# A change to a kernel

A Trainium2 kernel in Tile. Each change is traced through the code before it is run; then its result is given, and at the end why.

## The inputs

From the reference program:

~~~python
D_MODEL = 1024
BATCH = 1
SEQ = 2048
DEPTH = 1
DEC_BATCH = 8
DEC_SEQ = 1
PAST_LEN = 16384
PAGE_SIZE = 128
H_A = 4
DK = D_MODEL // 8
DV = D_MODEL // 8
QK_DIM = H_A * DK
V_DIM = H_A * DV
QKV_DIM = 2 * QK_DIM + V_DIM
CONV_A = 4
DELTA_CHUNK = 64
H_B = 4
D_B = D_MODEL // 8
SGU_DIM = H_B * D_B
SGU_CHUNK = 128
OFF_Z = QKV_DIM
OFF_BETA = OFF_Z + V_DIM
OFF_ALPHA = OFF_BETA + H_A
OFF_U = OFF_ALPHA + H_A
OFF_VB = OFF_U + SGU_DIM
IN_DIM = OFF_VB + SGU_DIM
MIX_DIM = V_DIM + SGU_DIM
D_FF = ((8 * D_MODEL // 3 + 127) // 128) * 128
CONV_F = 3
N_MOD = 6
EPS = 1e-6
kernel_name = "hymba_gdn_chunkmlp_convffn_adaln_step"
_first_inputs = setup_inputs
_narrow_inputs = setup_inputs
~~~

The reference program's inputs, by name, type and shape:

~~~text
x_prompt: float32 [1, 2048, 1024]
x_sample: float32 [8, 1, 1024]
state_delta: float32 [1, 8, 4, 128, 128]
state_qkv_conv: float32 [1, 8, 3, 1536]
state_ffn_conv: float32 [1, 8, 2, 5632]
c_prompt: float32 [1, 1024]
c_sample: float32 [8, 1024]
w_mod: float32 [1, 1024, 6144]
b_mod: float32 [1, 6144]
norm1: float32 [1, 1024]
w_in: float32 [1, 1024, 3080]
conv_qkv: float32 [1, 4, 1536]
a_log: float32 [1, 4]
dt_bias: float32 [1, 4]
gdn_norm: float32 [1, 128]
sgu_norm: float32 [1, 4, 128]
w_sgu: float32 [1, 4, 128, 128]
b_sgu: float32 [1, 4, 128]
w_out: float32 [1, 1024, 1024]
norm2: float32 [1, 1024]
w_up: float32 [1, 1024, 5632]
conv_ffn_w: float32 [1, 3, 5632]
conv_ffn_b: float32 [1, 5632]
w_down: float32 [1, 2816, 1024]
final_norm: float32 [1024]
~~~

## The kernel

This version passes the check below. Parts that the changes do not touch are left out, as marked.

~~~python
from contextlib import ExitStack
from itertools import chain
import numpy as np
import concourse.bass as bass
import concourse.tile as tile
from concourse import mybir
F32 = mybir.dt.float32
F32R = mybir.dt.float32r
BF16 = mybir.dt.bfloat16
AF = mybir.ActivationFunctionType
ALU = mybir.AluOpType
PSUM = bass.MemoryType.PSUM
DRAM = bass.MemoryType.DRAM
D = 1024
KT = 8
NS = 8
T = 2048
COLS = NS + T
NSEG = 4
SEG = 512
DFF = 2816
FT = 22
EPS = 1e-6
BIG = 1e30
HW = NS + T // 2
VEC = {}
_o = 0
for _n, _w in (("norm1", 8), ("norm2", 8), ("final", 8), ("b_mod", 48), ("cqkv", 48),
               ("cffn", 132), ("cffb", 44), ("gdn", 1), ("sgun", 4)):
    VEC[_n] = (_o, _w)
    _o += _w
NVEC = _o
NROW = 4 + 4 + 512 + 4
def trunk(ctx, tc, A, O):
    nc = tc.nc
    V, S_, G, PE = nc.vector, nc.scalar, nc.gpsimd, nc.tensor
    def pool(stack, name, bufs=1, **kw):
        return stack.enter_context(tc.tile_pool(name=name, bufs=bufs, **kw))
# ... lines 39 to 44 left out
    def psg():
        return pg.tile([128, 512], F32, tag="g", name="g")
    def pst():
        return pt.tile([128, 512], F32, tag="t", name="t")
    def psc():
        return pc.tile([128, 512], F32, tag="c", name="c")
    ident = con.tile([128, 128], F32, name="ident")
    upper = con.tile([128, 128], F32, name="upper")
    ones = con.tile([128, 128], F32, name="ones")
    vec = con.tile([128, NVEC], F32, name="vec")
    mod = con.tile([128, 48, 9], F32, name="mod")
    s1 = con.tile([128, 8, 9], F32, name="s1")
    s2 = con.tile([128, 8, 9], F32, name="s2")
    epst = con.tile([128, 1], F32, name="epst")
    halo = con.tile([128, 12, 3], F32, name="halo")
    halof = con.tile([128, 44, 2], F32, name="halof")
    nc.scalar.dma_start(out=vec, in_=A["vec"])
    nc.scalar.dma_start(out=ident, in_=A["ident"])
    nc.scalar.dma_start(out=upper, in_=A["upper"])
    V.memset(ones, 1.0)
    V.memset(epst, EPS)
    G.memset(halo, 0.0)
    G.memset(halof, 0.0)
    def vc(name, i=0, n=1):
        o, _ = VEC[name]
        return vec[:, o + i:o + i + n]
    x1d = [[dr.tile([128, HW], F32, name=f"x1d{i}_{k}") for k in range(KT)] for i in range(2)]
    h2d = [[dr.tile([128, HW], F32, name=f"h2d{i}_{k}") for k in range(KT)] for i in range(2)]
    def sub_lo(out, a, hi, eng=None):
        (eng or V).tensor_tensor(out=out, in0=a, in1=hi.bitcast(F32), op=ALU.subtract)
    def split(out_h, out_l, a, eng=None):
        S_.activation(out=out_h, in_=a, func=AF.Copy)
        sub_lo(out_l, a, out_h, eng)
    def blocks(W):
        n = -(-W // 512)
        return [(i * (W // n), W // n) for i in range(n)]
    def gemm_steps(ps, w, mov, c0, n, order=None):
        ks = order or range(len(mov))
        for k in ks:
            wh, wl = w[k]
            mh, ml = mov[k]
            PE.matmul(ps[:, :n], wh, mh[:, c0:c0 + n], start=k == ks[0], stop=False)
            PE.matmul(ps[:, :n], wh, ml[:, c0:c0 + n], start=False, stop=False)
            PE.matmul(ps[:, :n], wl, mh[:, c0:c0 + n], start=False, stop=k == ks[-1])
            yield 3 * n / 2400
    def run(steps):
        for _ in steps:
            pass
    def gemm(*a):
        run(gemm_steps(*a))
    def weave(main, side):
        now = ready = 0.0
        with tc.manual_schedule(engines={mybir.EngineType.PE}):
            for dt in main:
                now += dt
                while side and ready <= now:
                    step = next(side, None)
                    if step is None:
                        side = None
                    else:
                        now += step[0]
                        ready = now + step[1]
            if side:
                run(side)
    wp = pool(ctx, "wp")
    v4 = lambda a: a.rearrange("p (t i) -> p t i", t=4)
    def wslab(src):
        raw = wp.tile([128, 1024], F32, tag="wr", name="wr", bufs=2)
        nc.sync.dma_start(out=raw, in_=src)
        return raw
    def weight(src, p=wp, t=""):
        raw = wslab(src)
        wh = p.tile([128, 1024], F32R, tag="wh" + t, name="wh", bufs=2)
        wl = p.tile([128, 1024], F32R, tag="wl" + t, name="wl", bufs=2)
        split(wh, wl, raw)
        return [(wh[:, k * 128:(k + 1) * 128], wl[:, k * 128:(k + 1) * 128]) for k in range(KT)]
    def rstd_of(out, ps, n, width):
        S_.activation(out=out[:, :n], in_=ps[:, :n], func=AF.Sqrt, scale=1.0 / width, bias=epst[:, 0:1])
        V.reciprocal(out=out[:, :n], in_=out[:, :n])
    st1 = ExitStack()
    stp = ExitStack()
    p1 = pool(stp, "p1", side="right", reuse_waits="tile")
    hp = pool(st1, "hp", bufs=8, reuse_waits="tile")
    pa = pool(st1, "pa", reuse_waits="tile")
    mp = pool(st1, "mp", bufs=8, reuse_waits="tile")
    def small(shape, tag, bufs=2):
        return p1.tile(list(shape), F32, tag=tag, name=tag, bufs=bufs)
    def nm():
        return p1.tile([128, 520], F32, tag="nm", name="nm", bufs=3)
    def cv():
        return p1.tile([128, 520], F32, tag="cv", name="cv", bufs=4)
    def lt():
        return pa.tile([128, 512], F32, tag="lt", name="lt", bufs=3)
    def sv(shape=(128, 1024)):
        return pa.tile(list(shape), F32, tag="sv", name="sv", bufs=3)
    def uvt():
        return p1.tile([128, 2, 520], F32, tag="uv", name="uv", bufs=2)
    def big(pl, tag, shape=(128, 16, 128)):
        return pl.tile(list(shape), F32, tag=tag, name=tag)
    wsT = p1.tile([128, 4, 128], F32, name="wsT")
    rows = p1.tile([128, NROW], F32, name="rows")
    maskneg = p1.tile([128, 128], F32, name="maskneg")
    nega = p1.tile([128, 4], F32, name="nega")
    wbah = p1.tile([128, 240], F32R, name="wbah")
    cact = p1.tile([128, 8, 32], F32, name="cact")
    raws = p1.tile([128, 12, 8], F32, name="raws")
    zs = p1.tile([128, 4, 8], F32, name="zs")
    us = p1.tile([128, 4, 8], F32, name="us")
    gvs = p1.tile([128, 4, 8], F32, name="gvs")
    dt_b, alog, bsg = rows[:, 0:4], rows[:, 4:8], rows[:, 8:520].rearrange("p (h i) -> p h i", h=4)
    w00 = rows[:, 520:524]
    nd = dr.tile([4, 16, 32, 32], F32, name="nd")
    td = dr.tile([4, 16, 32, 32], F32, name="td")
    def mod_group(b, slabs):
        ps = pm.tile([128, 512], F32, tag="m", name="m")
        for n in range(16):
            i2, k = divmod(n, KT)
            i = 0
            while i < 4:
                wm = next(slabs)
                w = min(wm.shape[1], 1024 - i * 256)
                c = b * 2048 + i2 * 1024 + i * 256
                nc.sync.dma_start(out=wm[:, 0:w], in_=A["w_mod"][k * 128:(k + 1) * 128, c:c + w])
                for j in range(w // 256):
                    PE.matmul(ps[32 * i:32 * i + 32, i2 * 256:i2 * 256 + 256], cact[:, k, :],
                              wm[:, j * 256:(j + 1) * 256], start=k == 0, stop=k == KT - 1,
                              tile_position=(0, 32 * i))
                    i += 1
            yield
        m = nm()
        S_.activation(out=m[:, 0:512], in_=ps, func=AF.Copy)
        tp = pst()
        for j in range(4):
            PE.transpose(tp[:, j * 128:(j + 1) * 128], m[:, j * 128:(j + 1) * 128], ident)
        for j in range(4):
            f0 = b * 16 + (j // 2) * 8 + j % 2
            V.tensor_tensor(out=mod[:, f0:f0 + 7:2, :],
                            in0=tp[:, j * 128:(j + 1) * 128].rearrange("p (i c) -> p i c", i=4)[:, :, 0:9],
                            in1=vc("b_mod", f0, 7)[:, 0:7:2].unsqueeze(2).to_broadcast([128, 4, 9]), op=ALU.add)
        yield
    def mp_slabs():
        while True:
            for tag in ("mh", "ml"):
                yield mp.tile([128, 520], F32, tag=tag, name="slab")[:, 0:512]
    def scale_of(out, sc, nrm):
        V.scalar_tensor_tensor(out=out, in0=mod[:, sc:sc + 8, :], scalar=1.0,
                               in1=vc(nrm, 0, 8).unsqueeze(2).to_broadcast([128, 8, 9]),
                               op0=ALU.add, op1=ALU.mult)
    def load_x(s):
        c0 = 0 if s == 0 else NS + SEG * s
        W = SEG + (NS if s == 0 else 0)
        x = []
        for k in range(0, KT, 2):
            t = pa.tile([128, 2, 520], F32, tag="kqx", name="x", bufs=4)
            nc.sync.dma_start(out=t[:, :, :W], in_=A["xT"][k * 128:(k + 2) * 128, c0:c0 + W].rearrange(
                "(k p) w -> p k w", p=128))
            x += [t[:, 0], t[:, 1]]
        return c0, W, x
    def norm_sum(x, W):
        acc = nm()
        for k in range(KT):
            if k == 0:
                S_.activation(out=acc[:, :W], in_=x[k][:, :W], func=AF.Square)
            else:
                sq = nm()
                S_.activation(out=sq[:, :W], in_=x[k][:, :W], func=AF.Square)
                G.tensor_tensor(out=acc[:, :W], in0=acc[:, :W], in1=sq[:, :W], op=ALU.add)
        rstd = nm()
        for c0, n in blocks(W):
            ps = psc()
            PE.matmul(ps[:, :n], ones, acc[:, c0:c0 + n], start=True, stop=True)
            rstd_of(rstd[:, c0:c0 + n], ps, n, D)
        return rstd
    def qkv_tile(ft, h, W, out=None):
        w = weight(A["w_in"][ft])
        off = W - SEG
        cr = cv()
        V.tensor_copy(out=cr[:, 0:3], in_=halo[:, ft, :])
        acc = cv()
        for c0, n in blocks(W):
            ps = psg()
            gemm(ps, w, h, c0, n)
            o = off if c0 == 0 else 0
            if o:
                V.tensor_copy(out=raws[:, ft, :], in_=ps[:, 0:o])
            d0 = c0 + o - off
            S_.activation(out=cr[:, 3 + d0:3 + d0 + n - o], in_=ps[:, o:n], func=AF.Copy)
            S_.activation(out=acc[:, d0:d0 + n - o], in_=ps[:, o:n], func=AF.Copy, scale=vc("cqkv", ft * 4 + 3))
        V.tensor_copy(out=halo[:, ft, :], in_=cr[:, SEG:SEG + 3])
        acc = acc[:, 0:SEG]
        for j in (2, 1, 0):
            V.scalar_tensor_tensor(out=acc, in0=cr[:, j:j + SEG], scalar=vc("cqkv", ft * 4 + j),
                                   in1=acc, op0=ALU.mult, op1=ALU.add)
        acc = v4(acc)
        out = acc if out is None else out
        S_.activation(out=out, in_=acc, func=AF.Silu)
        return out
    def ba_tile(s, h, W):
        off = W - SEG
        nt = 5 if s == 0 else 4
        raw = nm()
        for b0, n in blocks(W):
            ps = psg()
            for k in range(KT):
                for i in range(2):
                    PE.matmul(ps[:, :n], wbah[:, k * 16:k * 16 + 128], h[k][i][:, b0:b0 + n],
                              start=k == 0 and i == 0, stop=k == KT - 1 and i == 1)
            S_.activation(out=raw[0:32, b0:b0 + n], in_=ps[0:32, :n], func=AF.Copy)
        ps = pst()
        for t in range(nt):
            c = off + 128 * t if t < 4 else 0
            PE.transpose(ps[:, t * 32:t * 32 + 32], raw[0:32, c:c + 128], ident[0:32, 0:32])
        ba = small((128, 5, 16), "ba")
        V.tensor_copy(out=ba[:, :nt], in_=ps[:, :nt * 32].rearrange("p (t c) -> p t c", c=32)[:, :, 0:16])
        bt = ba.rearrange("p t c -> p c t")[:, :, 0:nt]
        beta, g, x, e = (small((128, 4, 5), n) for n in ("beta", "g", "gx", "ge"))
        N = slice(0, nt)
        bc = lambda a: a.unsqueeze(2).to_broadcast([128, 4, nt])
        V.tensor_tensor(out=beta[:, :, N], in0=bt[:, 0:4], in1=bt[:, 8:12], op=ALU.add)
        V.tensor_tensor(out=x[:, :, N], in0=bt[:, 4:8], in1=bt[:, 12:16], op=ALU.add)
        V.tensor_tensor(out=x[:, :, N], in0=x[:, :, N], in1=bc(dt_b), op=ALU.add)
        V.scalar_tensor_tensor(out=e[:, :, N], in0=x[:, :, N], scalar=-1.0, in1=x[:, :, N],
                               op0=ALU.mult, op1=ALU.max)
        S_.activation(out=e[:, :, N], in_=e[:, :, N], func=AF.Exp, scale=-1.0)
        S_.activation(out=beta[:, :, N], in_=beta[:, :, N], func=AF.Exp, scale=-1.0)
        S_.activation(out=e[:, :, N], in_=e[:, :, N], func=AF.Ln, bias=ones[:, 0:1])
        V.scalar_tensor_tensor(out=g[:, :, N], in0=x[:, :, N], scalar=0.0, in1=e[:, :, N],
                               op0=ALU.max, op1=ALU.add)
        V.tensor_tensor(out=g[:, :, N], in0=g[:, :, N], in1=bc(nega), op=ALU.mult)
        V.tensor_scalar(out=beta[:, :, N], in0=beta[:, :, N], scalar1=1.0, scalar2=None, op0=ALU.add)
        V.reciprocal(out=beta[:, :, N], in_=beta[:, :, N])
        ps = psc()
        PE.matmul(ps[:, 0:16], upper, g[:, :, 0:4], start=True, stop=True)
        PE.matmul(ps[:, 16:32], ones, g[:, :, 0:4], start=True, stop=True)
        gc = small((128, 32), "gc")
        V.tensor_copy(out=gc, in_=ps[:, 0:32])
        ed = small((128, 32), "ed")
        V.tensor_tensor(out=ed[:, 0:16], in0=gc[:, 16:32], in1=gc[:, 0:16], op=ALU.subtract)
        V.tensor_copy(out=ed[:, 16:32], in_=gc[:, 16:32])
        S_.activation(out=ed, in_=ed, func=AF.Exp)
        return beta, g, gc, ed
    def square_sum(src, out, tag):
        junk = p1.tile([128, 128], BF16, tag="jk" + tag, name="jk")
        S_.activation(out=junk, in_=src, func=AF.Square, accum_out=out)
    def k_head(hd, Z):
        kq, gc, ed, beta = Z["kq"][hd], Z["gc"], Z["ed"], Z["beta"]
        gb = psc()
        for t in range(4):
            u = hd * 4 + t
            PE.matmul(gb[:, t * 128:(t + 1) * 128], gc[:, u:u + 1].to_broadcast([128, 128]), ident,
                      start=True, stop=True)
        dm = Z["A"][:, hd * 4:hd * 4 + 4, :]
        for t in range(4):
# ... lines 298 to 300 left out
        S_.activation(out=dm, in_=dm, func=AF.Exp)
        S_.activation(out=Z["eg"][:, hd], in_=v4(gb), func=AF.Exp)
        tk = pst()
        for t in range(4):
            PE.transpose(tk[:, t * 128:(t + 1) * 128], kq[:, t, 0, :], ident)
        sk = Z["ssq"][:, 0, hd * 4:hd * 4 + 4]
        for t in range(4):
            square_sum(tk[:, t * 128:(t + 1) * 128], sk[:, t:t + 1], "k")
        c = Z["c"][:, hd * 4:hd * 4 + 4]
        cd = Z["cd"][:, hd * 4:hd * 4 + 4]
        V.tensor_scalar(out=c, in0=sk, scalar1=EPS, scalar2=None, op0=ALU.add)
        V.reciprocal(out=c, in_=c)
        V.tensor_tensor(out=c, in0=c, in1=beta[:, hd, 0:4], op=ALU.mult)
        V.tensor_tensor(out=cd, in0=c, in1=ed[:, hd * 4:hd * 4 + 4], op=ALU.mult)
        for t in range(4):
            S_.activation(out=Z["ktok"][:, t, hd, :], in_=tk[:, t * 128:(t + 1) * 128], func=AF.Copy,
                          scale=cd[:, t:t + 1])
        gr = psc()
        for t in range(4):
            PE.matmul(gr[:, t * 128:(t + 1) * 128], kq[:, t, 0, :], kq[:, t, 0, :], start=True, stop=True)
        for t in range(4):
            V.scalar_tensor_tensor(out=Z["N"][:, hd * 4 + t, :], in0=gr[:, t * 128:(t + 1) * 128],
                                   scalar=c[:, t:t + 1], in1=dm[:, t, :], op0=ALU.mult, op1=ALU.mult)
    def q_head(hd, Z):
        kq = Z["kq"][hd]
        tq = pst()
        for t in range(4):
            PE.transpose(tq[:, t * 128:(t + 1) * 128], kq[:, t, 1, :], ident)
        for t in range(4):
            square_sum(tq[:, t * 128:(t + 1) * 128], Z["ssq"][:, 1, hd * 4 + t:hd * 4 + t + 1], "q")
        gr = psc()
        for t in range(4):
            PE.matmul(gr[:, t * 128:(t + 1) * 128], kq[:, t, 0, :], kq[:, t, 1, :], start=True, stop=True)
        for t in range(4):
            u = hd * 4 + t
            V.scalar_tensor_tensor(out=Z["A"][:, u, :], in0=gr[:, t * 128:(t + 1) * 128],
                                   scalar=Z["c"][:, u:u + 1], in1=Z["A"][:, u, :], op0=ALU.mult, op1=ALU.mult)
        for t in range(4):
            G.tensor_tensor(out=kq[:, t], in0=kq[:, t],
                            in1=Z["eg"][:, hd, t:t + 1, :].to_broadcast([128, 2, 128]), op=ALU.mult)
    def v_head(hd, vf, Z):
        tv = pst()
        for t in range(4):
            PE.transpose(tv[:, t * 128:(t + 1) * 128], vf[:, t, :], ident)
        for t in range(4):
            S_.activation(out=Z["vtok"][:, t, hd, :], in_=tv[:, t * 128:(t + 1) * 128], func=AF.Copy,
                          scale=Z["rt"][:, hd * 4 + t:hd * 4 + t + 1])
    def solve_load(Z):
        for b in range(4):
            nc.scalar.dma_start(out=nd[b].rearrange("u j i -> j u i"),
                                in_=Z["N"][32 * b:32 * b + 32, :, 32 * b:32 * b + 32])
        NB, TB = sv((64, 32, 32)), sv((64, 32, 32))
        nc.scalar.dma_start(out=NB, in_=nd.rearrange("b u j i -> (b u) j i"))
        G.memset(TB, 0.0)
        G.memset(TB.rearrange("p i c -> p (i c)")[:, 0:1024:33], 1.0)
        Z["NB"], Z["TB"], Z["TP"] = NB, TB, pa.tile([64, 256], F32, tag="TP", name="TP")
    def solve_steps(Z, js):
        NB, TB, TP = Z["NB"], Z["TB"], Z["TP"]
        for j in js:
            r, w = 31 - j, j + 1
            tmp = TP[:, 0:r * w].rearrange("p (i c) -> p i c", i=r)
            V.tensor_tensor(out=tmp, in0=NB[:, j, j + 1:32].unsqueeze(2).to_broadcast([64, r, w]),
                            in1=TB[:, j:j + 1, 0:w].to_broadcast([64, r, w]), op=ALU.mult)
            V.tensor_tensor(out=TB[:, j + 1:32, 0:w], in0=TB[:, j + 1:32, 0:w], in1=tmp, op=ALU.subtract)
    def solve_merge(Z):
        N, TT = Z["N"], Z["TT"]
        u32 = lambda a: a.rearrange("p (u c) -> p u c", u=16)
        nc.scalar.dma_start(out=td.rearrange("b u i c -> (b u) i c"), in_=Z["TB"])
        Tn = lt()
# ... lines 370 to 372 left out
        V.transpose(out=tr, in_=Tn)
# ... lines 374 to 376 left out
        TA = sv((128, 16, 64))
        V.memset(TA[0:32, :, 32:64], 0.0)
        for b in range(2):
            V.tensor_copy(out=TA[32 * b:32 * b + 32, :, 32 * b:32 * b + 32], in_=Tn[32 * b:32 * b + 32])
        px = psc()
        for u in range(16):
            for b1 in (0, 2):
                r1, r2 = 32 * b1, 32 * b1 + 32
                PE.matmul(px[r2:r2 + 32, u * 32:u * 32 + 32], N[r1:r1 + 32, u, r2:r2 + 32], Tn[r1:r1 + 32, u, :],
                          start=True, stop=True, tile_position=(r1, r2))
        Xs = u32(lt())
        for b1 in (0, 2):
            r2 = 32 * b1 + 32
            V.tensor_copy(out=Xs[r2:r2 + 32], in_=u32(px)[r2:r2 + 32])
        py = psc()
        for u in range(16):
            for b1 in (0, 2):
                r1, r2 = 32 * b1, 32 * b1 + 32
                PE.matmul(py[r1:r1 + 32, u * 32:u * 32 + 32], Xs[r2:r2 + 32, u, :], TT[r2:r2 + 32, u, r2:r2 + 32],
                          start=True, stop=True, tile_position=(r2, r1))
            PE.matmul(py[32:64, u * 32:u * 32 + 32], TT[32:64, u, 32:64], Xs[32:64, u, :],
                      start=True, stop=True, tile_position=(32, 32))
        for b1 in (0, 2):
            r1, r2 = 32 * b1, 32 * b1 + 32
            V.tensor_scalar(out=TT[r1:r1 + 32, :, r2:r2 + 32], in0=u32(py)[r1:r1 + 32],
                            scalar1=-1.0, scalar2=None, op0=ALU.mult)
        V.tensor_scalar(out=TA[32:64, :, 0:32], in0=u32(py)[32:64], scalar1=-1.0, scalar2=None, op0=ALU.mult)
        X2 = sv((128, 16, 64))
        u64 = lambda a: a.rearrange("p (u c) -> p u c", u=8)
        for hf in range(2):
            px = psc()
            for u in range(8):
                v = hf * 8 + u
                PE.matmul(px[64:128, u * 64:u * 64 + 64], N[0:64, v, 64:128], TA[0:64, v, :],
                          start=True, stop=True, tile_position=(0, 64))
            V.tensor_copy(out=X2[64:128, hf * 8:hf * 8 + 8], in_=u64(px)[64:128])
            py = psc()
            for u in range(8):
                v = hf * 8 + u
                PE.matmul(py[0:64, u * 64:u * 64 + 64], X2[64:128, v, :], TT[64:128, v, 64:128],
                          start=True, stop=True, tile_position=(64, 0))
            V.tensor_scalar(out=TT[0:64, hf * 8:hf * 8 + 8, 64:128], in0=u64(py)[0:64],
                            scalar1=-1.0, scalar2=None, op0=ALU.mult)
    def scan(Z):
        kq, ed, so = Z["kq"], Z["ed"], Z["so"]
        hs = [slice(h * 128, (h + 1) * 128) for h in range(4)]
        for t in range(4):
            S = Z["S"]
            ps = psc()
            for h in range(4):
                PE.matmul(ps[:, hs[h]], kq[h][:, t, 0, :], S[:, hs[h]], start=True, stop=True)
            yield 0.87, 1.2
            vt = Z["vtok"][:, t].rearrange("p h i -> p (h i)")
            w = lt()
            V.tensor_tensor(out=w, in0=vt, in1=ps, op=ALU.subtract)
            ps = psc()
            for h in range(4):
                PE.matmul(ps[:, hs[h]], Z["TT"][:, h * 4 + t, :], w[:, hs[h]], start=True, stop=True)
# ... lines 435 to 440 left out
            S2 = pa.tile([128, 512], F32, tag="S", name="S", bufs=2)
# ... lines 442 to 455 left out
        q2 = small((128, 16), "q2")
        V.tensor_scalar(out=q2, in0=Z["ssq"][:, 1, :], scalar1=EPS, scalar2=128.0 * EPS, op0=ALU.add, op1=ALU.mult)
        f = small((128, 16), "f")
        V.scalar_tensor_tensor(out=f, in0=Z["so"], scalar=1.0 / 128, in1=q2, op0=ALU.mult, op1=ALU.add)
        S_.activation(out=f, in_=f, func=AF.Sqrt)
        V.reciprocal(out=f, in_=f)
# ... lines 462 to 466 left out
    def gdn_post(Z, z, W, mix):
        off = W - SEG
        o = Z["vtok"]
        for h in range(4):
            tp = pst()
            for t in range(4):
                PE.transpose(tp[:, t * 128:(t + 1) * 128], o[:, t, h, :], ident)
            V.scalar_tensor_tensor(out=z[:, h, :], in0=tp, scalar=vc("gdn"), in1=z[:, h, :],
                                   op0=ALU.mult, op1=ALU.mult)
            mh, ml = mix[h]
            split(mh[:, off:W], ml[:, off:W], z[:, h, :])
    def act_steps(i, hx, W, func, out, smp):
        w = weight(A["w_in"][i])
        off = W - SEG
        for c0, n in blocks(W):
            ps = psg()
            yield from gemm_steps(ps, w, hx, c0, n)
            o = off if c0 == 0 else 0
            if o:
                S_.activation(out=smp, in_=ps[:, 0:o], func=func)
            d0 = c0 + o - off
            S_.activation(out=out[:, d0:d0 + n - o], in_=ps[:, o:n], func=func)
    def act_tile(*a):
        run(act_steps(*a))
# ... lines 491 to 502 left out
        S_.activation(out=ss, in_=ss, func=AF.Sqrt, scale=1.0 / 128, bias=epst[:, 0:1])
        V.reciprocal(out=ss, in_=ss)
# ... lines 505 to 507 left out
        ps = pst()
        for t in range(4):
            PE.matmul(ps[:, t * 128:(t + 1) * 128], v[:, t * 128:(t + 1) * 128], wsT[:, h, :], start=True, stop=True)
        V.scalar_tensor_tensor(out=v4(v), in0=v4(ps), scalar=vc("sgun", h),
                               in1=bsg[:, h:h + 1, :].to_broadcast([128, 4, 128]), op0=ALU.mult, op1=ALU.add)
        G.tensor_tensor(out=v, in0=v, in1=u, op=ALU.mult)
        mh, ml = mix[4 + h]
        split(mh[:, off:W], ml[:, off:W], v)
    def out_proj(fts, c0, W, mix, x1):
        off = W - SEG
        for ft in fts:
# ... lines 519 to 531 left out
            nc.sync.dma_start(out=x1d[c0 // HW][ft][:, c0 % HW:c0 % HW + W], in_=x[:, :W])
    def modulate(x, W, rstd, sc, sh0):
        off = W - SEG
        for k in range(KT):
            h = x[k]
            G.tensor_tensor(out=h[:, :W], in0=h[:, :W], in1=rstd[:, :W], op=ALU.mult)
            V.tensor_scalar(out=h[:, off:W], in0=h[:, off:W], scalar1=sc[:, k, 0:1],
                            scalar2=mod[:, sh0 + k, 0:1], op0=ALU.mult, op1=ALU.add)
            if off:
                V.tensor_tensor(out=h[:, :off], in0=h[:, :off], in1=sc[:, k, 1:9], op=ALU.mult)
                V.tensor_tensor(out=h[:, :off], in0=h[:, :off], in1=mod[:, sh0 + k, 1:9], op=ALU.add)
            yield k, h
    def norm_h(x, W, rstd):
        out = []
        for k, h in modulate(x, W, rstd, s1, 0):
            hh = hp.tile([128, 520], F32R, tag="hh", name="hh")
            hl = hp.tile([128, 520], F32R, tag="hl", name="hl")
            split(hh[:, :W], hl[:, :W], h[:, :W])
            out.append((hh, hl))
        return out
    def norm_h2(x, c0, W):
        rstd = norm_sum(x, W)
        for k, h in modulate(x, W, rstd, s2, 24):
            nc.sync.dma_start(out=h2d[c0 // HW][k][:, c0 % HW:c0 % HW + W], in_=h[:, :W])
    sbuf = {}
    def sblk(n, w):
        if n not in sbuf:
            if not sbuf:
                sbuf["tile"], sbuf["next"] = sv(), 0
            sbuf[n] = sbuf["tile"][:, sbuf["next"]:sbuf["next"] + w]
            sbuf["next"] += w
        return sbuf[n]
    def s48(n):
        return sblk(n, 32).rearrange("p (h s) -> p h s", h=4)
# ... lines 566 to 570 left out
        V.tensor_copy(out=nq[:, :, 0:2, :], in_=stq[:, :, 1:3, :])
        V.tensor_copy(out=nq[:, :, 2, :], in_=raws)
# ... lines 573 to 578 left out
        V.tensor_tensor(out=skf, in0=raws, in1=bw(3), op=ALU.mult)
# ... lines 580 to 582 left out
        S_.activation(out=skf, in_=skf, func=AF.Silu)
        return sk
    def load_state(b):
        s0 = nm()[:, 0:512].rearrange("p (h v) -> p h v", h=4)
        nc.sync.dma_start(out=s0, in_=A["st_delta"][b].rearrange("h k v -> k h v"))
        return s0
    def smp_delta(sk, beta, g):
        pr = sblk("pr", 96).rearrange("p (c h s) -> p c h s", c=3, h=4)
        V.tensor_tensor(out=pr[:, 0:2], in0=sk[:, 0:2], in1=sk[:, 0:2], op=ALU.mult)
        V.tensor_tensor(out=pr[:, 2], in0=sk[:, 0], in1=sk[:, 1], op=ALU.mult)
        ps = pst()
        PE.matmul(ps[:, 0:96], ones, pr.rearrange("p c h s -> p (c h s)"), start=True, stop=True)
        rqk = pr[:, 0:2]
        S_.activation(out=rqk.rearrange("p c h s -> p (c h s)"), in_=ps[:, 0:64], func=AF.Sqrt, bias=epst[:, 0:1])
        qk = s48("qk")
        V.tensor_copy(out=flat(qk), in_=ps[:, 64:96])
        V.reciprocal(out=rqk, in_=rqk)
        V.tensor_scalar(out=rqk[:, 0], in0=rqk[:, 0], scalar1=128.0 ** -0.5, scalar2=None, op0=ALU.mult)
        V.tensor_tensor(out=sk[:, 0:2], in0=sk[:, 0:2], in1=rqk, op=ALU.mult)
        V.tensor_tensor(out=qk, in0=qk, in1=rqk[:, 0], op=ALU.mult)
        V.tensor_tensor(out=qk, in0=qk, in1=rqk[:, 1], op=ALU.mult)
        ps = pst()
# ... lines 605 to 610 left out
        V.tensor_copy(out=flat(bb), in_=ps[:, 0:32])
        S_.activation(out=flat(eg), in_=ps[:, 32:64], func=AF.Exp)
        pq = pst()
        pv = pq[:, 0:64].rearrange("p (h s c) -> p c h s", h=4, s=8)
        for b in range(NS):
            s0 = load_state(b)
            for h in range(4):
                c = (h * 8 + b) * 2
                PE.matmul(pq[:, c:c + 2], s0[:, h, :], sk[:, 0:2, h, b], start=True, stop=True)
        vn, o = s48("vn"), s48("os")
        V.tensor_tensor(out=vn, in0=pv[:, 1], in1=eg, op=ALU.mult)
        V.tensor_tensor(out=vn, in0=sk[:, 2], in1=vn, op=ALU.subtract)
        V.tensor_tensor(out=vn, in0=vn, in1=bb, op=ALU.mult)
        V.tensor_tensor(out=o, in0=pv[:, 0], in1=eg, op=ALU.mult)
        V.tensor_tensor(out=qk, in0=qk, in1=vn, op=ALU.mult)
        V.tensor_tensor(out=o, in0=o, in1=qk, op=ALU.add)
        return vn, o, eg
    def smp_gate(o):
        qk = s48("qk")
        V.tensor_tensor(out=qk, in0=o, in1=o, op=ALU.mult)
        ps = pst()
        PE.matmul(ps[:, 0:32], ones, flat(qk), start=True, stop=True)
        rs = s48("rs")
        rstd_of(flat(rs), ps, 32, 128)
        V.tensor_tensor(out=o, in0=o, in1=rs, op=ALU.mult)
        V.scalar_tensor_tensor(out=o, in0=o, scalar=vc("gdn"), in1=zs, op0=ALU.mult, op1=ALU.mult)
        return o
    def smp_state(sk, vn, eg):
        tp = pst()
        PE.transpose(tp[0:32, 0:128], flat(sk[:, 1]), ident)
        PE.transpose(tp[0:32, 128:256], flat(vn), ident)
        kv = sblk("kv", 256)[0:32].rearrange("p (c i) -> p c i", c=2)
        V.tensor_copy(out=kv, in_=tp[0:32, 0:256].rearrange("p (c i) -> p c i", c=2))
        for b in range(NS):
            s0 = load_state(b)
            vm = nm()[0:32, 0:512].rearrange("p (h v) -> p h v", h=4)
            G.tensor_tensor(out=vm, in0=kv[:, 1:2, :].to_broadcast([32, 4, 128]),
                            in1=ident[0:32, b:32:8].unsqueeze(2).to_broadcast([32, 4, 128]), op=ALU.mult)
            ps = pst()
            PE.matmul(ps, kv[:, 0, :], vm.rearrange("p h i -> p (h i)"), start=True, stop=True)
            for h in range(4):
                V.scalar_tensor_tensor(out=s0[:, h, :], in0=s0[:, h, :], scalar=eg[:, h, b:b + 1],
                                       in1=ps[:, h * 128:(h + 1) * 128], op0=ALU.mult, op1=ALU.add)
            nc.sync.dma_start(out=O["nd_s"][b].rearrange("h k v -> k h v"), in_=s0)
    def smp_sgu():
        sq = s48("ssq_s")
        V.tensor_tensor(out=sq, in0=gvs, in1=gvs, op=ALU.mult)
        ps = pst()
        PE.matmul(ps[:, 0:32], ones, flat(sq), start=True, stop=True)
        rs = s48("rs_s")
        rstd_of(flat(rs), ps, 32, 128)
        V.tensor_tensor(out=gvs, in0=gvs, in1=rs, op=ALU.mult)
        V.tensor_tensor(out=gvs, in0=gvs, in1=vc("sgun", 0, 4).unsqueeze(2).to_broadcast([128, 4, 8]), op=ALU.mult)
        nc.scalar.dma_start(out=O["sgu_v"], in_=gvs)
        o = sq
        V.tensor_tensor(out=o, in0=gvs, in1=w00.unsqueeze(2).to_broadcast([128, 4, 8]), op=ALU.mult)
        V.tensor_tensor(out=o, in0=o, in1=bsg[:, :, 0:1].to_broadcast([128, 4, 8]), op=ALU.add)
        V.tensor_tensor(out=o, in0=o, in1=us, op=ALU.mult)
        return o
    def smp_mix(mix, k0, o):
        for k in range(4):
            mh, ml = mix[k0 + k]
            V.tensor_copy(out=mh[:, 0:NS], in_=o[:, k, :])
            sub_lo(ml[:, 0:NS], o[:, k, :], mh[:, 0:NS])
# ... lines 675 to 677 left out
    S_.activation(out=cact[:, :, 0:9], in_=c, func=AF.Silu)
# ... lines 679 to 682 left out
    wbav = wbah[:, 0:128].rearrange("p (k c) -> p k c", k=8)
    S_.activation(out=wbav[:, :, 0:8], in_=wba, func=AF.Copy)
    sub_lo(wbav[:, :, 8:16], wba, wbav[:, :, 0:8])
    c0, W, x = load_x(0)
    rstd = norm_sum(x, W)
    first = [wp.tile([128, 1024], F32, tag="wr", name="wr", bufs=2) for _ in range(2)]
    first += [sv() for _ in range(3)]
    first += [uvt().rearrange("p a b -> p (a b)")[:, 0:1024]]
    for pl, tag in ((pa, "nz"), (pa, "ve"), (p1, "TT"), (pa, "A"), (pa, "ktok")):
        t = pl.tile([128, 2, 1024], F32, tag=tag, name=tag)
# ... lines 693 to 695 left out
    nc.scalar.dma_start(out=wsT, in_=A["wsT"])
    G.tensor_tensor(out=wsT, in0=wsT, in1=upper.unsqueeze(1).to_broadcast([128, 4, 128]), op=ALU.mult)
    V.tensor_scalar(out=maskneg, in0=upper, scalar1=-1.0, scalar2=BIG, op0=ALU.add, op1=ALU.mult)
    S_.activation(out=nega, in_=alog, func=AF.Exp)
    V.tensor_scalar(out=nega, in0=nega, scalar1=-1.0, scalar2=None, op0=ALU.mult)
    scale_of(s1, 8, "norm1")
    S0 = pa.tile([128, 512], F32, tag="S", name="S", bufs=2)
    V.memset(S0, 0.0)
    def begin(s, h, W, extra=iter(())):
        Z = {}
# ... lines 706 to 713 left out
        Z["kq"] = [pa.tile([128, 4, 2, 128], F32, tag="kqx", name="kq", bufs=4) for _ in range(4)]
        for hd in range(4):
            qkv_tile(4 + hd, h, W, Z["kq"][hd][:, :, 0, :])
            k_head(hd, Z)
            for _ in range(2):
                next(extra, None)
        S_.activation(out=Z["rt"], in_=Z["ssq"][:, 0, :], func=AF.Sqrt, bias=epst[:, 0:1])
        solve_load(Z)
        return Z
    h = norm_h(x, W, rstd)
    state = S0
    extra = chain(mod_group(1, mp_slabs()), mod_group(2, mp_slabs()))
    Z = begin(0, h, W, extra)
    for s in range(NSEG):
        Z["S"] = state
        Z["TT"] = big(p1, "TT")
        G.memset(Z["TT"], 0.0)
        for hd in range(4):
# ... lines 732 to 734 left out
            for _ in range(4):
                next(extra, None)
        solve_merge(Z)
        Z["vtok"] = big(pa, "ve", (128, 4, 4, 128))
        for hd in range(4):
            v_head(hd, qkv_tile(8 + hd, h, W), Z)
            for _ in range(4):
                next(extra, None)
        for _ in extra:
            pass
# ... lines 745 to 747 left out
        mix = [(mp.tile([128, 520], F32R, tag="mh", name="mh"), mp.tile([128, 520], F32R, tag="ml", name="ml"))
               for _ in range(KT)]
        for hd in range(4):
            sgu(hd, h, W, mix)
# ... lines 752 to 766 left out
        if s + 1 < NSEG:
            c0, W, x = load_x(s + 1)
            h = norm_h(x, W, norm_sum(x, W))
        xa = big(p1, "TT", (128, 4, 520))
        x1 = [xa[:, k] for k in range(4)]
        for _ in range(2):
            t = uvt()
            x1 += [t[:, 0], t[:, 1]]
        out_proj(range(4), *last, x1)
        if s + 1 < NSEG:
            Z = begin(s + 1, h, W)
        if s == 0:
            smp_state(sk, vn, eg_s)
        out_proj(range(4, KT), *last, x1)
        if s + 1 < NSEG:
            norm_h2(x1, *last[:2])
# ... lines 783 to 787 left out
    def psd():
        rot[0] += 1
        pl, tag = ((pc, "c"), (pt, "t"), (pm, "m"))[rot[0] * 2 % 5 // 2]
        return pl.tile([128, 512], F32, tag=tag, name="d")
    def load_h2(c0, W):
        out = []
        for k in range(KT):
            raw = q1.tile([128, HW], F32, tag="acc", name="stage", bufs=4)
            nc.sync.dma_start(out=raw[:, :W], in_=h2d[c0 // HW][k][:, :W])
            hh = hp2.tile([128, HW], F32R, tag="hh", name="hh")
            hl = hp2.tile([128, HW], F32R, tag="hl", name="hl")
            split(hh[:, :W], hl[:, :W], raw[:, :W])
            out.append((hh, hl))
        return out
    def up(ft, h2, W):
        off = W - 1024
        w = weight(A["w_up"][ft])
        raw = q1.tile([128, 2 + 1024], F32, tag="raw", name="raw", bufs=3)
        V.tensor_copy(out=raw[:, 0:2], in_=halof[:, ft, :])
        acc = q1.tile([128, HW], F32, tag="acc", name="acc", bufs=4)
        for b0, n in blocks(W):
            ps = psg()
            gemm(ps, w, h2, b0, n)
            o = off if b0 == 0 else 0
            if o:
                V.tensor_copy(out=nfs[:, ft, 1, :], in_=ps[:, 0:o])
                V.scalar_tensor_tensor(out=acc[:, 0:o], in0=ps[:, 0:o], scalar=vc("cffn", ft * 3 + 2),
                                       in1=pref[:, ft, :], op0=ALU.mult, op1=ALU.add)
            d0 = b0 + o - off
            S_.activation(out=raw[:, 2 + d0:2 + d0 + n - o], in_=ps[:, o:n], func=AF.Copy)
            S_.activation(out=acc[:, b0 + o:b0 + n], in_=ps[:, o:n], func=AF.Identity,
                          scale=vc("cffn", ft * 3 + 2), bias=vc("cffb", ft))
        V.tensor_copy(out=halof[:, ft, :], in_=raw[:, 1024:1026])
        for j in (1, 0):
            V.scalar_tensor_tensor(out=acc[:, off:W], in0=raw[:, j:j + 1024], scalar=vc("cffn", ft * 3 + j),
                                   in1=acc[:, off:W], op0=ALU.mult, op1=ALU.add)
        return acc
    def pair(i, h2, W):
        a = up(i, h2, W)
        S_.activation(out=a[:, :W], in_=a[:, :W], func=AF.Silu)
        b = up(FT + i, h2, W)
        V.tensor_tensor(out=a[:, :W], in0=a[:, :W], in1=b[:, :W], op=ALU.mult)
        mh = q1.tile([128, HW], F32R, tag="midh", name="midh", bufs=3)
        ml = q1.tile([128, HW], F32R, tag="midl", name="midl", bufs=3)
        split(mh[:, :W], ml[:, :W], a[:, :W])
        return mh, ml
    def down(i0, mids, W, xa):
        off = W - 1024
        w = [weight(A["w_down"][i0 + j], q2, "d") for j in range(len(mids))]
        for b0, n in blocks(W):
            for ft in range(KT):
                ps = psd()
                gemm(ps, [w[j][ft] for j in range(len(mids))], mids, b0, n)
                o = off if b0 == 0 else 0
                if o:
                    smp = q2.tile([128, 8], F32, tag="smp", name="smp", bufs=2)
                    V.tensor_tensor(out=smp, in0=ps[:, 0:o], in1=mod[:, 40 + ft, 1:9], op=ALU.mult)
                    V.tensor_tensor(out=xa[ft][:, 0:o], in0=xa[ft][:, 0:o], in1=smp, op=ALU.add)
                V.scalar_tensor_tensor(out=xa[ft][:, b0 + o:b0 + n], in0=ps[:, o:n], scalar=mod[:, 40 + ft, 0:1],
                                       in1=xa[ft][:, b0 + o:b0 + n], op0=ALU.mult, op1=ALU.add)
    def final(c0, W, xa):
        for b0, n in blocks(W):
            acc = q2.tile([128, 512], F32, tag="sq", name="sacc", bufs=3)
            for k in range(KT):
                if k == 0:
                    S_.activation(out=acc[:, :n], in_=xa[k][:, b0:b0 + n], func=AF.Square)
                else:
                    sq = q2.tile([128, 512], F32, tag="sq", name="sq", bufs=3)
                    S_.activation(out=sq[:, :n], in_=xa[k][:, b0:b0 + n], func=AF.Square)
                    G.tensor_tensor(out=acc[:, :n], in0=acc[:, :n], in1=sq[:, :n], op=ALU.add)
            ps = psd()
            PE.matmul(ps[:, :n], ones, acc[:, :n], start=True, stop=True)
            r = q2.tile([128, 512], F32, tag="sq", name="r", bufs=3)
            rstd_of(r, ps, n, D)
            for k in range(KT):
                V.scalar_tensor_tensor(out=xa[k][:, b0:b0 + n], in0=xa[k][:, b0:b0 + n], scalar=vc("final", k),
                                       in1=r[:, :n], op0=ALU.mult, op1=ALU.mult)
                nc.sync.dma_start(out=O["yT"][k * 128:(k + 1) * 128, c0 + b0:c0 + b0 + n], in_=xa[k][:, b0:b0 + n])
    h2 = load_h2(0, HW)
    norm_h2(x1, *last[:2])
    stp.close()
    q2 = pool(st2, "q2", side="right", reuse_waits="tile")
    stf = q2.tile([128, 44, 2, 8], F32, name="stf")
    pref = q2.tile([128, 44, 8], F32, name="pref")
    nfs = q2.tile([128, 44, 2, 8], F32, name="nfs")
    nc.scalar.dma_start(out=stf, in_=A["st_ffn"])
    wf = vc("cffn", 0, 132).rearrange("p (f j) -> p f j", j=3)
    tmf = q2.tile([128, 512], F32, tag="sq", name="tmf", bufs=3)[:, 0:352].rearrange("p (f s) -> p f s", f=44)
    V.tensor_tensor(out=pref, in0=stf[:, :, 0, :], in1=wf[:, :, 0:1].to_broadcast([128, 44, 8]), op=ALU.mult)
    V.tensor_tensor(out=tmf, in0=stf[:, :, 1, :], in1=wf[:, :, 1:2].to_broadcast([128, 44, 8]), op=ALU.mult)
    V.tensor_tensor(out=pref, in0=pref, in1=tmf, op=ALU.add)
    V.tensor_tensor(out=pref, in0=pref, in1=vc("cffb", 0, 44).unsqueeze(2).to_broadcast([128, 44, 8]), op=ALU.add)
    V.tensor_copy(out=nfs[:, :, 0, :], in_=stf[:, :, 1, :])
    done = None
    for hf in range(2):
        c0, W = (0, HW) if hf == 0 else (HW, 1024)
        h2 = load_h2(c0, W) if hf else h2
        pend = None
        for c in range(FT // 2):
            m0 = pair(2 * c, h2, W)
            if c == 0:
                if done:
                    final(*done)
                xa = []
                for k in range(KT):
                    x = q2.tile([128, HW], F32, tag="xa", name="xa", bufs=8)
                    nc.sync.dma_start(out=x[:, :W], in_=x1d[c0 // HW][k][:, :W])
                    xa.append(x)
            if pend:
                down(*pend, W, xa)
            m1 = pair(2 * c + 1, h2, W)
            pend = (2 * c, [m0, m1])
        down(*pend, W, xa)
        done = (c0, W, xa)
    final(*done)
    nc.scalar.dma_start(out=O["nffn_p"], in_=halof)
    nc.scalar.dma_start(out=O["nffn_s"], in_=nfs)
    st2.close()
def _layout(i):
    f = lambda n: np.asarray(i[n])
    fm = lambda v, n: v.reshape(n, 128, -1).transpose(1, 0, 2).reshape(128, -1)
    x = np.concatenate([f("x_sample")[:, 0], f("x_prompt")[0]], 0)
    c = np.concatenate([f("c_prompt"), f("c_sample")], 0)
    w_in = f("w_in")[0]
    cols = np.concatenate([w_in[:, 0:2048], w_in[:, 2056:3080]], 1)
    tiles = lambda w: w.reshape(8, 128, -1, 128).transpose(2, 1, 0, 3).reshape(-1, 128, 1024)
    vec = np.concatenate([
        fm(f("norm1")[0], 8), fm(f("norm2")[0], 8), fm(f("final_norm"), 8), fm(f("b_mod")[0], 48),
        fm(f("conv_qkv")[0].T, 12), fm(f("conv_ffn_w")[0].T, 44), fm(f("conv_ffn_b")[0], 44),
        f("gdn_norm")[0][:, None], f("sgu_norm")[0].T], 1)
    w_sgu = f("w_sgu")[0]
    b_sgu = f("b_sgu")[0]
    rows = np.concatenate([f("dt_bias")[0], f("a_log")[0], b_sgu.reshape(-1), w_sgu[:, 0, 0]])
    st_q = f("state_qkv_conv")[0].transpose(2, 1, 0).reshape(12, 128, 3, 8).transpose(1, 0, 2, 3)
    st_f = f("state_ffn_conv")[0].transpose(2, 1, 0).reshape(44, 128, 2, 8).transpose(1, 0, 2, 3)
    return {
        "xT": x.T, "cT": c.T.reshape(8, 128, 9).transpose(1, 0, 2), "w_mod": f("w_mod")[0],
        "w_in": tiles(cols), "w_ba": w_in[:, 2048:2056].reshape(8, 128, 8).transpose(1, 0, 2),
        "w_out": tiles(f("w_out")[0]), "w_up": tiles(f("w_up")[0]),
        "w_down": f("w_down")[0].reshape(22, 128, 1024),
        "vec": vec, "rows": rows, "wsT": w_sgu.transpose(2, 0, 1),
        "st_qkv": st_q, "st_ffn": st_f, "st_delta": f("state_delta")[0],
        "ident": np.eye(128, dtype=np.float32), "upper": np.triu(np.ones((128, 128), np.float32)),
    }
_OUTS = {
    "yT": (D, COLS), "nd_p": (4, 128, 128), "nd_s": (8, 4, 128, 128), "nqkv_p": (128, 12, 3),
    "nqkv_s": (128, 12, 3, 8), "nffn_p": (128, 44, 2), "nffn_s": (128, 44, 2, 8), "sgu_v": (128, 4, 8),
}
def _unpack(r):
    y = r["yT"].T
    q_p = r["nqkv_p"].transpose(2, 1, 0).reshape(1, 1, 3, 1536)
    f_p = r["nffn_p"].transpose(2, 1, 0).reshape(1, 1, 2, 5632)
    q_s = r["nqkv_s"].transpose(3, 2, 1, 0).reshape(1, 8, 3, 1536)
    f_s = r["nffn_s"].transpose(3, 2, 1, 0).reshape(1, 8, 2, 5632)
    sv = r["sgu_v"].transpose(2, 1, 0).reshape(1, 8, 1, 4, 128)
    c = np.ascontiguousarray
    return (c(y[NS:])[None], c(y[:NS])[:, None], r["nd_p"][None, None], r["nd_s"][None],
            c(q_p), c(q_s), c(f_p), c(f_s), c(sv))
def build(nc, arrays):
    A = {n: nc.dram_tensor(f"in_{n}", a.shape, F32, kind="ExternalInput").ap() for n, a in arrays.items()}
    O = {n: nc.dram_tensor(f"out_{n}", s, F32, kind="ExternalOutput").ap() for n, s in _OUTS.items()}
    with tile.TileContext(nc, schedule_with_timeline_sim=True) as tc:
        with ExitStack() as ctx:
            trunk(ctx, tc, A, O)
def kernel(**inputs):
    import concourse.bacc as bacc
    from concourse.bass_utils import run_bass_kernel_spmd
    arrays = {n: np.ascontiguousarray(a) for n, a in _layout(inputs).items()}
    nc = bacc.Bacc("TRN2", target_bir_lowering=False, num_devices=1)
    build(nc, arrays)
    r = run_bass_kernel_spmd(nc, [{f"in_{n}": a for n, a in arrays.items()}], core_ids=[0])
    return _unpack({n: np.asarray(r.results[0][f"out_{n}"]).reshape(s) for n, s in _OUTS.items()})
~~~

## The check

Each version is built for the chip and then run in the instruction-level simulator with its race detector on. The run must end, and the outputs must be finite and agree with the reference within bounds. A version can fail by a data race, a semaphore race, a deadlock, NaN or inf, wrong values, a read of memory that it has not written, or a refusal by the build. The simulator fills memory that was never written with NaN and refuses most reads of bytes that still belong to an earlier tile. Tile gives a tile its slot at its first write; tiles of one tag take their slots in the order in which the code first writes them, while other ready work may be reordered; a deadlock over slots is found when the kernel is built.

## Change 1, to the kernel above

~~~diff
--- before.py
+++ after.py
@@ -121,6 +121,18 @@
     def rstd_of(out, ps, n, width):
         S_.activation(out=out[:, :n], in_=ps[:, :n], func=AF.Sqrt, scale=1.0 / width, bias=epst[:, 0:1])
         V.reciprocal(out=out[:, :n], in_=out[:, :n])
+    def token_rstd(pl, bank, acc, n, c):
+        m = n // c
+        ps = bank()
+        for i in range(m):
+            PE.matmul(ps[0:c, i:i + 1], acc[:, i * c:i * c + c], ones[:, 0:1], start=True, stop=True)
+        r = pl.tile([128, 4], F32, tag="rtok", name="rtok", bufs=2)
+        rstd_of(r[0:c], ps[0:c], m, D)
+        ps = bank()
+        for i in range(m):
+            PE.matmul(ps[:, i * c:i * c + c], r[0:c, i:i + 1].to_broadcast([c, 128]), ident[0:c, 0:c],
+                      start=True, stop=True)
+        return ps
     st1 = ExitStack()
     stp = ExitStack()
     p1 = pool(stp, "p1", side="right", reuse_waits="tile")
@@ -211,9 +223,8 @@
                 G.tensor_tensor(out=acc[:, :W], in0=acc[:, :W], in1=sq[:, :W], op=ALU.add)
         rstd = nm()
         for c0, n in blocks(W):
-            ps = psc()
-            PE.matmul(ps[:, :n], ones, acc[:, c0:c0 + n], start=True, stop=True)
-            rstd_of(rstd[:, c0:c0 + n], ps, n, D)
+            ps = token_rstd(p1, psc, acc[:, c0:c0 + n], n, 65 if n == 260 else 128)
+            S_.activation(out=rstd[:, c0:c0 + n], in_=ps[:, :n], func=AF.Copy)
         return rstd
     def qkv_tile(ft, h, W, out=None):
         w = weight(A["w_in"][ft])
@@ -831,10 +842,10 @@
         ml = q1.tile([128, HW], F32R, tag="midl", name="midl", bufs=3)
         split(mh[:, :W], ml[:, :W], a[:, :W])
         return mh, ml
-    def down(i0, mids, W, xa):
+    def down(i0, mids, W, xa, blks=None, after=None):
         off = W - 1024
         w = [weight(A["w_down"][i0 + j], q2, "d") for j in range(len(mids))]
-        for b0, n in blocks(W):
+        for b0, n in blks or blocks(W):
             for ft in range(KT):
                 ps = psd()
                 gemm(ps, [w[j][ft] for j in range(len(mids))], mids, b0, n)
@@ -845,24 +856,22 @@
                     V.tensor_tensor(out=xa[ft][:, 0:o], in0=xa[ft][:, 0:o], in1=smp, op=ALU.add)
                 V.scalar_tensor_tensor(out=xa[ft][:, b0 + o:b0 + n], in0=ps[:, o:n], scalar=mod[:, 40 + ft, 0:1],
                                        in1=xa[ft][:, b0 + o:b0 + n], op0=ALU.mult, op1=ALU.add)
-    def final(c0, W, xa):
-        for b0, n in blocks(W):
-            acc = q2.tile([128, 512], F32, tag="sq", name="sacc", bufs=3)
-            for k in range(KT):
-                if k == 0:
-                    S_.activation(out=acc[:, :n], in_=xa[k][:, b0:b0 + n], func=AF.Square)
-                else:
-                    sq = q2.tile([128, 512], F32, tag="sq", name="sq", bufs=3)
-                    S_.activation(out=sq[:, :n], in_=xa[k][:, b0:b0 + n], func=AF.Square)
-                    G.tensor_tensor(out=acc[:, :n], in0=acc[:, :n], in1=sq[:, :n], op=ALU.add)
-            ps = psd()
-            PE.matmul(ps[:, :n], ones, acc[:, :n], start=True, stop=True)
-            r = q2.tile([128, 512], F32, tag="sq", name="r", bufs=3)
-            rstd_of(r, ps, n, D)
-            for k in range(KT):
-                V.scalar_tensor_tensor(out=xa[k][:, b0:b0 + n], in0=xa[k][:, b0:b0 + n], scalar=vc("final", k),
-                                       in1=r[:, :n], op0=ALU.mult, op1=ALU.mult)
-                nc.sync.dma_start(out=O["yT"][k * 128:(k + 1) * 128, c0 + b0:c0 + b0 + n], in_=xa[k][:, b0:b0 + n])
+            if after:
+                after(b0, n)
+    def final(c0, b0, n, xa, fast=False):
+        acc = q2.tile([128, 512], F32, tag="sq", name="sacc", bufs=3)
+        for k in range(KT):
+            if k == 0:
+                S_.activation(out=acc[:, :n], in_=xa[k][:, b0:b0 + n], func=AF.Square)
+            else:
+                sq = q2.tile([128, 512], F32, tag="sq", name="sq", bufs=3)
+                S_.activation(out=sq[:, :n], in_=xa[k][:, b0:b0 + n], func=AF.Square)
+                (V if fast else G).tensor_tensor(out=acc[:, :n], in0=acc[:, :n], in1=sq[:, :n], op=ALU.add)
+        r = token_rstd(q2, psd, acc, n, n // 4 if n % 128 else 128)
+        for k in range(KT):
+            V.scalar_tensor_tensor(out=xa[k][:, b0:b0 + n], in0=xa[k][:, b0:b0 + n], scalar=vc("final", k),
+                                   in1=r[:, :n], op0=ALU.mult, op1=ALU.mult)
+            nc.sync.dma_start(out=O["yT"][k * 128:(k + 1) * 128, c0 + b0:c0 + b0 + n], in_=xa[k][:, b0:b0 + n])
     h2 = load_h2(0, HW)
     norm_h2(x1, *last[:2])
     stp.close()
@@ -886,8 +895,8 @@
         for c in range(FT // 2):
             m0 = pair(2 * c, h2, W)
             if c == 0:
-                if done:
-                    final(*done)
+                for b in blocks(HW) if hf else ():
+                    final(0, *b, done)
                 xa = []
                 for k in range(KT):
                     x = q2.tile([128, HW], F32, tag="xa", name="xa", bufs=8)
@@ -897,9 +906,10 @@
                 down(*pend, W, xa)
             m1 = pair(2 * c + 1, h2, W)
             pend = (2 * c, [m0, m1])
-        down(*pend, W, xa)
-        done = (c0, W, xa)
-    final(*done)
+        if hf == 0:
+            down(*pend, W, xa)
+            done = xa
+    down(*pend, W, xa, [(0, 512), (512, 256), (768, 256)], lambda b0, n: final(c0, b0, n, xa, n < 512))
     nc.scalar.dma_start(out=O["nffn_p"], in_=halof)
     nc.scalar.dma_start(out=O["nffn_s"], in_=nfs)
     st2.close()
~~~

### Trace

1. The diff, hunk by hunk.
 - `token_rstd` is new. It uses two tiles from `bank()`, tag `rtok` of shape [128, 4] with two slots, and reads `ones`, `ident` and `epst`.
 - `norm_sum` replaces the ones-matmul and `rstd_of` by `token_rstd(p1, psc, ...)` and a ScalarE copy into `rstd`.
 - `down` gains `blks` and `after`.
 - `final` handles one block, optionally adds on VectorE, and reads the factor from PSUM instead of a `sq` tile.
 - In the first `pair` of the second half, `final` runs over `blocks(HW)` with `done` as the old `xa`.
 - The last `down` moves behind the loop, with blocks 512, 256, 256 and `final` as callback.

2. Shapes. `blocks(520)` gives two of 260, so `c` = 65 and m = 4. `blocks(512)` gives one of 512, so `c` = 128 and m = 4. `blocks(1032)` gives three of 344; 344 % 128 = 88, so `c` = 344 // 4 = 86 and m = 4. The tail has 512 (m = 4) and 256 (`c` = 128, m = 2). In each case m·c = n, so every column is covered, and m never exceeds the four columns of `rtok`.

3. First matmul group: `PE.matmul(ps[0:c, i:i + 1], acc[:, i * c:i * c + c], ones[:, 0:1], start=True, stop=True)`. The stationary operand is [128, c], the moving one [128, 1], the output [c, 1]. For n = 260, i = 0 covers tokens 0–64 and i = 3 covers 195–259. Does the later `start=True` in the same bank damage column 0? The Trainium skill's PSUM page says `first_mm` clears bits, not data, over the bank and the written quadrants. Each column receives a single matmul, so a cleared bit loses nothing. M = 65 sets bits on 96 partitions, but no later matmul here accumulates. All of `ps[0:c, 0:m]` is written before the read.

4. `rstd_of(r[0:c], ps[0:c], m, D)`. It becomes an activation on [c, m] with `bias=epst[:, 0:1]`, then an in-place reciprocal on `r[0:c, 0:m]`. Is a 128-partition bias beside 65 or 86 partitions of data a fault? `epst` is fully written by `V.memset(epst, EPS)`, so every consumed lane has EPS. The instruction carries one active-channel count, by the Trainium skill's SBUF page, and the bias is a per-partition pointer, so lanes 0 to c−1 take their own values and the rest are unused. On the engine the meaning is right. The printed lines show no earlier activation with this unequal count. Whether the builder or simulator demands equal counts is not shown, and stays as residual risk rather than a demonstrated failure.

5. Second group: `r[0:c, i:i + 1].to_broadcast([c, 128])` against `ident[0:c, 0:c]`. Output element [p, j] is the sum over k of r[k, i]·ident[k, j], which is r[j, i]. It goes to column i·c + j, the token from which it was computed. For n = 344, i = 3, columns 258–343 are written, the last being 343. Both operands start at partition 0 with the same K = c, and unwritten rows c..127 of `r` are never read. Multiplying by one and zeros leaves the factor intact because the printed rows are finite. The output has 128 partitions and at most 512 fp32, one bank.

6. `norm_sum` readers. `rstd[:, c0:c0 + n]` is filled from `ps[:, :n]`, so for W = 520 columns 0–259 and 260–519 are both written before `modulate` reads `rstd[:, :W]`. Is `p1` still open at the last call? `norm_h2(x1, *last[:2])` stands before `stp.close()`, which closes the question.

7. PSUM slots. Each `token_rstd` asks for a second bank after the last reader of the first, `rstd_of`, is already in the code, so that release does not depend on the second bank. In `psd`, `rot * 2 % 5 // 2` runs t, m, c, t, c. The second tile is read by eight VectorE instructions and then freed; none waits on a later bank. No circular wait appears.

8. `final` operands. `in0=xa` is SBUF and `in1=r[:, :n]` is PSUM, one PSUM tensor input, which VectorE may take. GpSimd still sees only SBUF `acc` and `sq`; the `fast` version is VectorE on the same tiles. The `sq` tag holds `acc` plus two rotating squares, and now lacks the third use `r`, so its pressure falls.

9. Tail ordering. At hf = 1, c = 10, `pend` is (20, [m0, m1]); the loop ends and `down` uses W = 1024, giving off = 0 and no sample branch. Blocks [0, 512), [512, 768), [768, 1024) cover the row once. `after(0, 512)` comes after all eight `ft` updates of that block, so all k are final before squaring. Later blocks touch other `xa` columns. The lambda sees c0 = HW and the new `xa`, so output columns are 1032 to 2055. Could `w` lose its slots? Its two `d` tiles per tag stay current, and `final` allocates none.

10. First half. `down` runs at hf = 0 and then `done = xa`. At hf = 1 the three finals precede the new `xa` allocations, so the eight old slots are read before reuse, with c0 = 0 and blocks 0, 344, 688.

11. Space. With q2 open: constants 5544, `wp` 24576, q1 53592, `hp2` 66048 (if eight slots as in `hp`), q2 62656; together 212416. Padding to 32 bytes adds about 128, and `rtok` 64, making 212608 against about 212,800. The first stage grows by the same 64 bytes; its full total cannot be formed because of left-out tiles.

12. Forecast. No ordering, value or slot fault follows from the printed lines. The riskiest new access is the 65- or 86-lane activation with the full-height `epst`; the line `V.memset(epst, EPS)` and the single channel count support it, with an equal-shape check by the builder the main doubt. A pass is expected.

Verdict before the run: it passes the check (chance of passing: 69 in 100).

### Result

The version was refused by the build.

~~~text
AssertionError: activation bias partition size mismatch: AP[0] has 128 partitions, AP[1] has 65 partitions
  line 698, in trunk: rstd = norm_sum(x, W)
  line 226, in norm_sum: ps = token_rstd(p1, psc, acc[:, c0:c0 + n], n, 65 if n == 260 else 128)
  line 130, in token_rstd: rstd_of(r[0:c], ps[0:c], m, D)
  line 122, in rstd_of: S_.activation(out=out[:, :n], in_=ps[:, :n], func=AF.Sqrt, scale=1.0 / width, bias=epst[:, 0:1])
~~~

## Trying a fix

Step 4 left this open: AP[0], 128 partitions, is `epst[:, 0:1]`; AP[1], 65, is the data cut by `rstd_of(r[0:c], ps[0:c], m, D)` for 260-token blocks. In `final`, 86 would mismatch likewise. Cutting the bias to `out.shape[0]` inside `rstd_of` serves every caller.

~~~diff
--- before.py
+++ after.py
@@ -120,5 +120,6 @@
         return [(wh[:, k * 128:(k + 1) * 128], wl[:, k * 128:(k + 1) * 128]) for k in range(KT)]
     def rstd_of(out, ps, n, width):
-        S_.activation(out=out[:, :n], in_=ps[:, :n], func=AF.Sqrt, scale=1.0 / width, bias=epst[:, 0:1])
+        S_.activation(out=out[:, :n], in_=ps[:, :n], func=AF.Sqrt, scale=1.0 / width,
+                      bias=epst[0:out.shape[0], 0:1])
         V.reciprocal(out=out[:, :n], in_=out[:, :n])
     def token_rstd(pl, bank, acc, n, c):
~~~

Bias and data now have 65, 86 or 128 partitions alike, all starting at partition 0; callers with full height keep all 128 lanes of `epst`. No tile or instruction is added, so the space total stands. The build stopped at the first `norm_sum`, so the matmuls with 65 or 86 rows, the extra PSUM banks and the moved tail are still untested. The narrow margin of step 11 is the main remaining doubt; a pass is likely. Chance of passing: 80 in 100.

The patched version passed the check.

The run confirms that the bias height was the whole fault for this check; it also met the build with the 65- and 86-row matmuls and the moved tail, though no run tested those alone, and the patched version was not run on a chip. The patch cures the fault, keeps the whole change and gives up no overlap. "serves every caller" holds for the printed callers; no other printed place needs mending.

## Why change 1 failed

The builder requires an activation's bias to have as many partitions as the data; the rule comes from the assertion, not from what the engine would compute. Before the change, every printed caller of `rstd_of` handed it full-height operands: `rstd[:, c0:c0 + n]`, `flat(rs)` and `r`. That protected the untrimmed bias line.

On a chip. The build refuses this version, so no program exists and nothing reaches a chip.

The trace in hindsight. Step 4 stood on the exact line and named the exact mismatch, then let it go: "stays as residual risk rather than a demonstrated failure". It leaned on the surplus lanes of `epst` being unused. That argues from what the instruction would compute, which does not settle whether the builder takes operands of unequal height.

The printed code gave a warning. `token_rstd` trims `ident[0:c, 0:c]` and `r[0:c, i:i + 1]` to c rows; only the bias, hidden in the older helper, was left untrimmed. Step 4 itself noticed that no printed activation had used such unequal counts, so the passing build was no evidence for them. Step 12 then called the builder check the main doubt and still expected a pass.

The space sum of step 11 recounts to 212608 bytes against about 212,800, given its assumption of eight slots in `hp2`. The patched version showed no second fault.

To carry over. When a change passes partition-sliced tiles into an existing helper, list every operand the helper takes from outside its arguments, such as a bias column, and check that its partition count is the one that the instruction reading it requires beside the slice. This builder refuses an activation whose bias has a different partition size.
